# A change to a kernel

A Trainium2 kernel in raw Bass. Each change is traced through the code before it is run; then its result is given, and at the end why.

## The inputs

From the reference program:

~~~python
D_MODEL = 2048
BATCH = 1
SEQ = 256
DEPTH = 1
ATT_HEADS = 16
ATT_KV_HEADS = 2
HEAD_DIM = 64
ATT_WIDTH = ATT_HEADS * HEAD_DIM
KV_WIDTH = ATT_KV_HEADS * HEAD_DIM
GROUP = ATT_HEADS // ATT_KV_HEADS
WINDOW = 128
BLOCK = 128
ROT_DIM = HEAD_DIM // 4
ROPE_THETA = 500000.0
HG_HEADS = 8
HG_EXPAND = 128
HG_HEAD_V = 128
HG_F_WIDTH = HG_HEADS * HG_EXPAND
HG_V_WIDTH = HG_HEADS * HG_HEAD_V
CHUNK = 64
N_LB = DEPTH + 1
FFN_HIDDEN = ((8 * D_MODEL // 3 + 255) // 256) * 256
N_MOD = 6
IN_COLS = ATT_WIDTH + 2 * KV_WIDTH + 2 * HG_F_WIDTH + 2 * HG_V_WIDTH + 2 * D_MODEL
EPS = 1e-6
PLE_DIM = 256
ATT_HEAD_DIM = 64
ATT_WIDTH_2 = D_MODEL // 2
ATT_HEADS_2 = ATT_WIDTH_2 // ATT_HEAD_DIM
BAND_CHUNKS = 9
MAX_REL_DIST = 256
GLA_HEADS = 4
GLA_WIDTH = D_MODEL // 2
GLA_DV = GLA_WIDTH // GLA_HEADS
GLA_KEY_WIDTH = GLA_WIDTH // 2
GLA_DK = GLA_KEY_WIDTH // GLA_HEADS
GLA_GATE_RANK = 16
GLA_GATE_TAU = 16.0
MIX_WIDTH = ATT_WIDTH_2 + GLA_WIDTH
D_FF = 5632
CONV_WIDTH = 3
def setup_inputs(seed=0):
    out = dict(first_inputs(seed))
    for name, value in second_inputs(seed + 1).items():
        if name != "x":
            out[name + "_2"] = value
    return out
def setup_inputs(seed=0):
    import zlib
    import numpy as np
    out = dict(_drawn_inputs(seed))
    spreads = {}
    factors = {'attn_sinks': 2.68,
     'hg_lower_bounds': 3.502,
     'gla_norm_w_2': 3.563,
     'b_ffn_conv_2': 4.668,
     'norm_ple_w_2': 27.221,
     'att_rel_bias_2': 3.854}
    for name, (base, spread) in spreads.items():
        noise = np.random.default_rng([zlib.crc32(name.encode()), seed]).standard_normal(out[name].shape)
        drawn = base * np.exp(spread * noise) if base else spread * noise
        out[name] = __import__('jax').numpy.asarray(drawn.astype(out[name].dtype))
    for name, factor in factors.items():
        out[name] = (out[name] * factor).astype(out[name].dtype)
    return out
~~~

## The kernel

This version passes the check below. Parts that the changes do not touch are left out, as marked.

~~~python
from contextlib import ExitStack, contextmanager
import numpy as np
import concourse.bass as bass
from concourse import mybir
from concourse.alu_op_type import AluOpType as ALU
ACT = mybir.ActivationFunctionType
AX_X = mybir.AxisListType.X
F32 = mybir.dt.float32
F32R = mybir.dt.float32r
I32 = mybir.dt.int32
P = 128
TOK = 256
# ... lines 13 to 133 left out
        after = self.split_turn
# ... lines 135 to 138 left out
        return (self.split0 + i * self.split_turn + at, at % 4, after - at,
                2 * (self.n0 + i * self.turn + j) + h, b, h, full, self.units[j][3])
    def vector_items(self, i, idx):
        if idx >= len(self.halves):
            i, idx = i + 1, idx - len(self.halves)
        at = next(n for n, x in enumerate(self.items) if x[1:] == ("half", idx))
        found = []
        while True:
            number, kind, n = self.items[at]
            after = self.items[at + 1][0] if at + 1 < len(self.items) else 2 * self.turn
            found.append((kind, i, n, number, after - number))
            at += 1
            if at == len(self.items) or self.items[at][1] == "half":
                return found
    def mod_done(self, i, n):
        number = next(x[0] for x in self.items if x[1:] == ("mod", 4 * n + 3))
        return 8 + 2 * (self.n0 + i * self.turn) + number + 1
    def mod_sum(self, i, n):
        return self.mod_base // 4 + i * len(self.sums) + n
    def unit_number(self, i, j):
        return self.n0 + i * self.turn + j
    def done(self, i, g):
        g_, j, h, _ = self.halves[self.end[g] - 1]
        return 4 + self.split0 + i * self.split_turn + self.split_at[j] + h + 1
    def free(self, i, g):
        p = self.pair[g]
        return 1 + self.q0[p] + i * self.qper[p] + self.use[g]
    def freed(self, i, g):
        return self.free(i, g) + 1
class Plan:
    def __init__(self):
        self.n, self.split, self.fill, self.q, self.mod_units = 0, 0, [0] * 4, [0, 0], 0
        full = (KD, COLS)
        half = (ATT_W // P, COLS)
        self.first = Phase(self, 1, [full, full, (KD, 2 * KV_W), full], quarters=True)
        self.mix_in = Phase(self, 1, [None] * 4 + [full] * 7
                            + [full, half] * (2 * D // COLS) + [full] * (D // COLS),
                            mod=[0] * 4 + [2, 2, 2, 1, 1, 2, 2] + [0] * 4 + [2, 1] * 3
                            + [3, 1] * 3 + [4, 4, 4, 3])
        self.up1, self.down1 = [], []
        for _, n in FFN_PARTS:
            self.up1.append(Phase(self, n, [full, full]))
            self.down1.append(Phase(self, 2, [(4 * n, COLS), (4 * n, COLS)], mod=[0, 4]))
        self.mix_in2 = Phase(self, 1, [full] * 8 + [None] + [full] * 4
                             + [half] * (D // COLS))
        self.mix_out2 = Phase(self, D // COLS // 2, [half, half], pair0=1)
        self.proj = [Phase(self, 1, [(2 * PLE // P, COLS // 2)] * 2, pair0=1, tight=True)]
        self.up2, self.down2 = [], []
        for _, n in FFN_PARTS:
            self.up2.append(Phase(self, n, [full, full]))
            self.down2.append(Phase(self, 2, [(4 * n, COLS), (4 * n, COLS)]))
        self.proj.append(Phase(self, 1, [(2 * PLE // P, COLS // 2)] * 2, tight=True))
        self.ple = Phase(self, 1, [full] * (D // COLS))
ALL_BANKS = (1, 1, 1, 1)
SIDE = {
    (5, 0): [("rope", ALL_BANKS)],
    (5, 1): [("rope4", (1, 0, 0, 0))],
    (5, 2): [("attn0_s0", ALL_BANKS)],
    (6, 0): [("mod_in0", (0, 0, 0, 1))],
    (6, 1): [("attn0_t0", ALL_BANKS)],
    (6, 2): [("attn0_s1", ALL_BANKS)],
    (7, 0): [("attn0_v0", (1, 0, 0, 0))],
    (7, 1): [("attn0_t1", ALL_BANKS)],
    (7, 2): [("attn0_s2", ALL_BANKS)],
    (8, 0): [("attn0_v1", (1, 0, 0, 0))],
    (8, 1): [("attn0_t2", ALL_BANKS)],
    (8, 2): [("attn0_s3", ALL_BANKS)],
    (9, 0): [("attn0_v2", (1, 0, 0, 0)), ("mod_in1", (0, 0, 0, 1))],
    (9, 1): [("attn0_t3", ALL_BANKS)],
    (10, 0): [("attn0_v3", (1, 0, 0, 0))],
    (10, 1): [("att0", ALL_BANKS)],
    (10, 2): [("diag0", ALL_BANKS)],
    (11, 0): [("level0", ALL_BANKS)],
    (11, 1): [("mod_in2", (0, 0, 0, 1))],
    (11, 2): [("level1", ALL_BANKS)],
    (12, 1): [("level2", ALL_BANKS)],
    (13, 1): [("level3", ALL_BANKS)],
    (13, 2): [("level4", ALL_BANKS)],
    (15, 0): [("level5", ALL_BANKS)],
    (16, 1): [("rec0_k", ALL_BANKS)],
# ... lines 219 to 226 stand in the diff
    (25, 2): [("mod_in7", (0, 0, 0, 1))],
    (26, 0): [("merged_a", ALL_BANKS)],
    (26, 1): [("merged_b", (1, 1, 0, 0))],
    (27, 0): [("merged_c", (1, 1, 0, 0))],
    (27, 2): [("mod_in8", (0, 0, 0, 1))],
    (28, 1): [("mod_in9", (0, 0, 0, 1))],
    (29, 1): [("mod_in10", (0, 0, 0, 1))],
    (30, 1): [("mod_in11", (0, 0, 0, 1))],
}
LEVEL_EXP = {(10, 2): 0, (11, 0): 1, (11, 2): 2, (12, 1): 3, (13, 0): 4, (14, 0): 5}
LEVEL_FACTORS = {(10, 2): 0, (11, 1): 1, (12, 0): 2, (13, 0): 3, (13, 1): 4, (14, 1): 5}
LEVEL_GRAM = {(11, 0): 0, (11, 2): 1, (12, 1): 2, (13, 1): 3, (13, 2): 4, (15, 0): 5}
# ... lines 239 to 245 stand in the diff
    (2, 1): [("conv", ALL_BANKS)],
    (4, 0): [("low_rank", (0, 1, 0, 0))],
    (4, 2): [("attn1_s0", ALL_BANKS)],
    (5, 1): [("attn1_t0", ALL_BANKS)],
    (5, 2): [("attn1_s1", ALL_BANKS)],
    (6, 0): [("attn1_v0", (1, 0, 0, 0))],
    (6, 1): [("attn1_t1", ALL_BANKS)],
    (6, 2): [("attn1_s2", ALL_BANKS)],
    (7, 0): [("attn1_v1", (1, 0, 0, 0))],
    (7, 1): [("attn1_t2", ALL_BANKS)],
    (7, 2): [("attn1_s3", ALL_BANKS)],
    (9, 0): [("attn1_v2", (1, 0, 0, 0))],
    (9, 1): [("attn1_t3", ALL_BANKS)],
    (9, 2): [("gate", (1, 1, 0, 0))],
    (10, 0): [("attn1_v3", (1, 0, 0, 0))],
    (10, 1): [("att1", ALL_BANKS)],
    (11, 2): [("gla", (1, 1, 0, 0)), ("rec1_k", (0, 0, 1, 1))],
    (12, 1): [("ple", (1, 0, 0, 0))],
    (13, 0): [("rec1_u0", (1, 1, 0, 0)), ("rec1_u1", (0, 0, 1, 1))],
    (13, 1): [("rec1_u2", (1, 1, 0, 0))],
    (14, 0): [("rec1_o", ALL_BANKS)],
    (15, 1): [("heads1", ALL_BANKS)],
}
SCORES_2 = {(4, 2): 0, (5, 2): 1, (6, 2): 2, (7, 2): 3}
TURN_2 = {(5, 1): 0, (6, 1): 1, (7, 1): 2, (9, 1): 3}
VALUES_2 = {(6, 0): 0, (7, 0): 1, (9, 0): 2, (10, 0): 3}
def parts(phase, g):
    n = phase.end[g] - (phase.end[g - 1] if g else 0)
    return {8: [(0, 3), (3, 6), (6, 8)], 4: [(0, 2), (2, 4)], 0: []}[n]
def bank_uses(plan):
    uses = [("c", (1, 0, 0, 0)), ("norm0", (2, 2, 2, 2)), ("cols", (1, 0, 0, 0)), ("bias", (1, 0, 0, 0)),
            ("ada", (4, 0, 0, 0)), ("first_kv", (0, 1, 0, 0)), ("first_qh", (0, 0, 1, 1))]
    for at in sorted(SIDE):
        uses += SIDE[at]
    uses += [
        ("norm1", (2, 2, 2, 2)), ("up1_0", (FFN_PARTS[0][1],) * 4), ("mod_down0", (0, 0, 0, 2)),
        ("up1_1", (FFN_PARTS[1][1],) * 4), ("mod_down1", (0, 0, 0, 2)),
        ("norm2", (2, 2, 2, 2))]
    for at in sorted(SIDE_2):
        uses += SIDE_2[at]
    return uses + [
        ("norm3", (2, 2, 2, 2)), ("up2_0", (FFN_PARTS[0][1],) * 4),
        ("up2_1", (FFN_PARTS[1][1],) * 4),
        ("norm4", (2, 2, 2, 2))]
UNCOUNTED = ("first_kv", "first_qh", "up1_0", "up1_1", "up2_0", "up2_1")
def bank_bases(plan):
    at, full, base, full_base = [0] * 4, [0] * 4, {}, {}
    for name, uses in bank_uses(plan):
        base[name], full_base[name] = tuple(at), tuple(full)
        at = [a + u for a, u in zip(at, uses)]
        if name not in UNCOUNTED:
            full = [a + u for a, u in zip(full, uses)]
    return base, full_base
@contextmanager
def turns(eng, n, first=0):
    if n == first + 1:
        yield first
    else:
        with eng.Fori(first, n) as i:
            yield i
def build_program(nc, a, out):
    plan = Plan()
    bank0, bank_full0 = bank_bases(plan)
    with ExitStack() as ctx:
        def sb(name, shape, dt=F32):
            return ctx.enter_context(nc.sbuf_tensor(name, shape, dt))
        sems = {}
        def sem(name):
            if name not in sems:
                sems[name] = ctx.enter_context(nc.semaphore(name))
            return sems[name]
        X0 = -(-nc.sbuf_base // 32) * 32
        x = sb("x", [P, TT, D])
        tokbuf = sb("tokbuf", [P, TT, D])
        h_both = sb("h_both", [P, 2, KD, TOK], F32R)
        h_hi, h_lo = h_both[:, 0, :, :], h_both[:, 1, :, :]
        raw = sb("raw", [P, 4, KU, COLS])
        w_hi = sb("w_hi", [P, 4, 2, COLS], F32R)
        w_lo = sb("w_lo", [P, 4, 2, COLS], F32R)
        GATE0 = -(-nc.sbuf_base // 32) * 32
# ... lines 326 to 449 left out
        bank_full = [sem(f"bank_full{n}") for n in range(4)]
# ... lines 451 to 466 left out
        def filled(name, b, k=0):
            return bank_full0[name][b] + k + 1
# ... lines 469 to 478 left out
        def mod_bias_uses(ph, i, n):
            first, per = [0, 0], [0, 0]
            for other, *_ in MODS:
                now = [0, 0]
                for m in range(len(other.sums)):
                    now[mod_buffer(other, m)] += 1
                if other is ph:
                    per = now
                    break
                first = [f + other.iters * x for f, x in zip(first, now)]
            b = mod_buffer(ph, n)
            before = sum(mod_buffer(ph, m) == b for m in range(n))
            return first[b] + i * per[b] + before + 1
        def load_mod(sp, ph, i, j, q):
            n = q // 4
            place_ = mod_place(ph, n)
            g = mod_column(ph, i, n)
            if q % 4 == 0:
                s_ = ph.mod_sum(i, n) + 1 - ph.buffers
                if ph.iters > 1 or s_ > 0:
                    sp.wait_ge(sem("mod_summed"), s_)
                if ph.iters > 1:
                    sp.sem_inc(sem("slot_seen"), 1)
                b = mod_buffer(ph, n)
                sp.wait_ge(sem("mod_b_zero"), place_ + 1)
                sp.dma_start(mod_b[place_][0:1, b, :], a["b_ada"][:, bass.ds(g * COLS, COLS)]
                             ).then_inc(mod_b_full[b], 16)
            sp.wait_ge(split_lo, 2 * ph.unit_number(i, j) + 2)
            if ph.iters > 1:
                sp.sem_inc(sem("slot_seen"), 1)
            sp.dma_start(raw[:, j % 4], cut(w_ada, (q % 4) * KU, KU, g * COLS, COLS)
                         ).then_inc(raw_full[j % 4], 16)
        def add_mod(dve, ph, i, q, number, inc):
            n = q // 4
            place_ = mod_place(ph, n)
            j = number // 2
            acc = mod_acc[place_][:, mod_buffer(ph, n), :]
            done = 3 * (ph.mod_base + i * ph.mod_units + q)
            dve.wait_ge(raw_full[j % 4], 16 * (ph.fill0[j % 4] + i * ph.per[j % 4] + ph.occ[j] + 1))
            if q % 4 == 0:
                s_ = ph.mod_sum(i, n) + 1 - ph.buffers
                if ph.iters > 1 or s_ > 0:
                    dve.wait_ge(sem("mod_summed"), s_)
                dve.wait_ge(mod_b_full[mod_buffer(ph, n)], 16 * mod_bias_uses(ph, i, n))
            else:
                before = next(x[0] for x in ph.items if x[1:] == ("mod", q - 1))
                dve.wait_ge(split_lo, 8 + 2 * (ph.n0 + i * ph.turn) + before + 1)
            for k in range(KU):
                cc = cols[:, ROW["c"] + (q % 4) * KU + k:ROW["c"] + (q % 4) * KU + k + 1]
                if k:
                    dve.wait_ge(sem("mod_order"), done + k)
                start = mod_b[place_][:, mod_buffer(ph, n), :] if q % 4 == 0 and k == 0 else acc
                ins = nc.vector.scalar_tensor_tensor(acc, raw[:, j % 4, k, :], cc, start,
                                                     ALU.mult, ALU.add)
                if k < KU - 1:
                    ins.then_inc(sem("mod_order"), 1)
                else:
                    ins.then_inc(split_lo, inc)
        def sum_pe(pe, acc, o, as_rows):
            if as_rows:
                return pe.matmul(o, ones[:], acc, start=True, stop=True, skip_group_check=True)
            for f in range(4):
                part = slice(f * P, (f + 1) * P)
                mm = pe.matmul(o[:, f:f + 1], acc[:, part], ones[:, 0:1], start=(f == 0), stop=(f == 3),
                               skip_group_check=True)
            return mm
        def mod_bank(ph, i, n):
            name = mod_of(ph)
            if name == "mod_in":
                return f"mod_in{n}", 0
            return name, i * len(ph.sums) + n
        def mod_pe(pe, ph, i, g, only=None):
            for n, due in enumerate(ph.sums):
                if (due != g) if only is None else n != only:
                    continue
                place_ = mod_place(ph, n)
                b = mod_buffer(ph, n)
                stage, k = mod_bank(ph, i, n)
                pe.wait_ge(split_lo, ph.mod_done(i, n))
                pe.wait_ge(bank_free[3], fill(stage, 3, k))
# ... lines 559 to 572 stand in the diff
                else:
                    dst = gate_row[:, bass.ds((c % 4 + i) * COLS, COLS)]
                    ins = nc.vector.tensor_tensor(dst, dst, bank[:, 3, :], ALU.mult)
                ins.then_inc(bank_free[3], 1)
        def load_phase(sp, ph, source):
            with turns(sp, ph.iters) as i:
                for j, (g, k0, nk, ncol) in enumerate(ph.units):
                    if g == "mod":
                        load_mod(sp, ph, i, j, k0)
                        continue
                    sp.wait_ge(split_lo, 2 * ph.unit_number(i, j) + 2)
                    if ph.iters > 1:
                        sp.sem_inc(sem("slot_seen"), 1)
                    b = ph.buffer(j)
                    sp.dma_start(raw[:, b, 0:nk, 0:ncol], source(i, g, k0, nk, ncol)
                                 ).then_inc(raw_full[b], 16)
        def split_w_hi(act, ph, i, first, last):
            for idx in range(first, last):
                m, slot, inc, _, rs, h, full, ncol = ph.half(i, idx)
                act.wait_ge(raw_full[rs], full)
                act.wait_ge(w_used, m + 1)
                nc.scalar.activation(w_hi[:, slot, :, 0:ncol], raw[:, rs, 2 * h:2 * h + 2, 0:ncol],
                                     ACT.Copy).then_inc(split_hi, inc)
        def split_w_lo(dve, ph, i, first, last):
            for idx in range(first, last):
                m, slot, _, _, rs, h, full, ncol = ph.half(i, idx)
                for kind, turn, n, number, inc in ph.vector_items(i, idx):
                    if kind == "mod":
                        add_mod(dve, ph, turn, n, number, inc)
                        continue
                    dve.wait_ge(split_hi, m + 1)
                    nc.vector.tensor_tensor(w_lo[:, slot, :, 0:ncol],
                                            raw[:, rs, 2 * h:2 * h + 2, 0:ncol],
                                            w_hi[:, slot, :, 0:ncol].bitcast(F32),
                                            ALU.subtract).then_inc(split_lo, inc)
        def span(ph, g, final=False, part=None):
            first = (ph.end[g - 1] if g else 0) + 4
            last = ph.end[g] + 4
            if part is not None:
                first, last = first + part[0], first + part[1]
            if final:
                first, last = min(first, len(ph.halves)), min(last, len(ph.halves))
            return first, last
        def products(pe, ph, i, g, hi, lo, k_first=0, transposed=False, ready=None,
                     hidden=None, part=None):
            ps = psum[ph.pair[g]]
            start, stop = (ph.end[g - 1] if g else 0), ph.end[g]
            part = part or (0, stop - start)
            if part[0] == 0:
                pe.wait_ge(psum_free[ph.pair[g]], ph.free(i, g))
            for idx in range(start + part[0], start + part[1]):
                _, slot, inc, m, _, _, _, ncol = ph.half(i, idx)
                pe.wait_ge(split_lo, 8 + m + 1)
                if hidden and hidden[2] == 0 and idx % 2 == 0:
                    pe.wait_ge(hidden[0], hidden[1] + ph.halves[idx][3] // 4)
                if ready:
                    tile_ready(pe, ready, (k_first + ph.halves[idx][3]) // 2)
                for kk in range(2):
                    k = k_first + ph.halves[idx][3] + kk
                    first = idx == start and kk == 0
                    last = idx == stop - 1 and kk == 1
                    wh, wl = w_hi[:, slot, kk, :], w_lo[:, slot, kk, :]
                    if not transposed:
                        for t in range(TT):
                            o = ps[:, t, 0:ncol]
                            xh, xl = hi[:, k, t * P:(t + 1) * P], lo[:, k, t * P:(t + 1) * P]
                            pe.matmul(o, xh, wh[:, 0:ncol], start=first, stop=False,
                                      skip_group_check=True)
                            pe.matmul(o, xh, wl[:, 0:ncol], start=False, stop=False,
                                      skip_group_check=True)
                            mm = pe.matmul(o, xl, wh[:, 0:ncol], start=False, stop=last,
                                           skip_group_check=True)
                    else:
                        for f in range(-(-ncol // P)):
                            n = min(P, ncol - f * P)
                            o = ps[0:n, f // 2, (f % 2) * TOK:(f % 2 + 1) * TOK]
                            fh, fl = wh[:, f * P:f * P + n], wl[:, f * P:f * P + n]
                            pe.matmul(o, fh, hi[:, k, :], start=first and f % 2 == 0, stop=False,
                                      skip_group_check=True)
                            pe.matmul(o, fh, lo[:, k, :], start=False, stop=False,
# ... lines 653 to 696 left out
        def ada_dve(dve, q, u):
# ... lines 698 to 700 left out
            if u == 0 and q >= 2:
                dve.wait_ge(bank_full[0], filled("ada", 0, q - 2))
# ... lines 703 to 715 left out
        def first_h_dve(dve, chain, q):
            dve.wait_ge(bank_full[0], filled("ada", 0, q))
# ... lines 718 to 769 left out
        def transpose_pe(pe, stage, src, tiles, r=None, first=0):
            for b in range(tiles // 2):
                transpose_pair_pe(pe, stage, src, b, r, first)
        def transpose_pair_pe(pe, stage, src, b, r=None, first=0):
            pe.wait_ge(bank_free[b % 4], fill(stage, b % 4, b // 4))
# ... lines 775 to 784 left out
        def up_products(pe, ph, i, g, stage, ready=None, part=(0, 8)):
            region = pairs if g == 0 else bank
            if part[0] == 0:
# ... lines 788 to 790 left out
                if g:
                    for b in range(4):
                        pe.wait_ge(bank_free[b], fill(stage, b, i))
# ... lines 794 to 820 left out
        def normed_products(pe, ph, stage, r, transposed=False, up=None):
            for b in range(4):
                transpose_pair_pe(pe, stage, x, b, r)
            for h in range(KD // 2):
                if up:
                    up_products(pe, ph, 0, 0, up, ready=stage, part=(h, h + 1))
                else:
                    products(pe, ph, 0, 0, h_hi, h_lo, transposed=transposed, ready=stage, part=(h, h + 1))
                if h < 4:
                    transpose_pair_pe(pe, stage, x, 4 + h, r)
        def split_act(act, stage, hi, tiles, gain=None, shift=None, between=None, ahead=4):
            for b in range(tiles // 2):
                if between and b > ahead:
                    split_w_hi(act, between, 0, b - 1, b)
                if shift is not None:
                    act.wait_ge(sem(f"{stage}_scaled"), b + 1)
                    nc.scalar.activation(hi[:, 2 * b:2 * b + 2, :], tmp[:, b % 2, :, :], ACT.Copy
                                         ).then_inc(sem(f"{stage}_hi"), 1)
                    continue
                act.wait_ge(bank_full[b % 4], filled(stage, b % 4, b // 4))
                if gain is None:
                    nc.scalar.activation(hi[:, 2 * b:2 * b + 2, :],
                                         bank[:, b % 4, :].rearrange("p (k t) -> p k t", k=2),
                                         ACT.Copy).then_inc(sem(f"{stage}_hi"), 1)
                    continue
                for k in range(2):
                    f = 2 * b + k
                    nc.scalar.activation(hi[:, f, :], bank[:, b % 4, k * TOK:(k + 1) * TOK],
                                         ACT.Identity, scale=gain[:, f:f + 1]
                                         ).then_inc(sem(f"{stage}_hi"), 1)
            if between:
                split_w_hi(act, between, 0, 7, 8)
        def split_dve(dve, stage, hi, lo, tiles, gain=None, shift=None, between=None, ahead=4):
            def lower(b):
                dve.wait_ge(sem(f"{stage}_hi"), b + 1)
# ... lines 856 to 858 left out
            if shift is not None:
                for b in range(tiles // 2):
                    dve.wait_ge(bank_full[b % 4], filled(stage, b % 4, b // 4))
                    if b >= 2:
                        dve.wait_ge(bank_free[(b - 2) % 4], emptied(stage, (b - 2) % 4, (b - 2) // 4))
# ... lines 864 to 868 left out
                    ins.then_inc(sem(f"{stage}_scaled"), 1)
# ... lines 870 to 877 left out
            for b in range(tiles // 2):
                if between and b > ahead:
                    split_w_lo(dve, between, 0, b - 1, b)
                if gain is None:
                    dve.wait_ge(sem(f"{stage}_hi"), b + 1)
# ... lines 883 to 887 left out
                dve.wait_ge(sem(f"{stage}_hi"), 2 * b + 2)
# ... lines 889 to 896 left out
        def tile_ready(pe, stage, b):
            if isinstance(stage, list):
                stage, b = stage[b]
            pe.wait_ge(bank_free[b % 4], emptied(stage, b % 4, b // 4))
# ... lines 901 to 962 left out
        def softmax_dve(dve, chain, r, b, s, mask):
            if r == 1:
                dve.wait_ge(sem("toep_masked"), 1)
            for hh in range(4):
                h = 4 * b + hh
                dve.wait_ge(bank_full[hh], filled(f"attn{r}_s{b}", hh))
# ... lines 969 to 1001 left out
        def turn_act(act, r, b, p_):
            if b:
                act.wait_ge(bank_full[0], filled(f"attn{r}_v{b - 1}", 0))
            for hh in range(4):
                act.wait_ge(bank_full[hh], filled(f"attn{r}_t{b}", hh))
# ... lines 1007 to 1022 left out
        def values_dve(dve, chain, r, b):
# ... lines 1024 to 1028 left out
            dve.wait_ge(bank_full[0], filled(f"attn{r}_v{b}", 0))
# ... lines 1030 to 1087 left out
        def recurrence_keys_act(act, r):
            heads, dv, _, _, kt, _, _, _, sq = REC[r]
            for b in range(2 * heads // 4):
                o = KEY_BANK[r] + b
                act.wait_ge(bank_full[o], filled(f"rec{r}_k", o))
# ... lines 1093 to 1095 left out
        def recurrence_squares_act(act, r):
            for b in range(4):
                act.wait_ge(bank_full[b], filled(f"rec{r}_o", b))
            nc.scalar.activation(junk[:], bank[:].rearrange("p b c -> p (b c)"), ACT.Square
                                 ).then_inc(sem(f"rec{r}_sq"), 1)
        def recurrence_states_dve(dve, r, chunks):
            heads, dv, _, _, _, _, _, st, _ = REC[r]
            per_bank = COLS // dv
            for c in chunks:
                for n in range(2):
                    b = 2 * (c % 2) + n
                    dve.wait_ge(bank_full[b], filled(f"rec{r}_u{c}", b))
# ... lines 1108 to 1273 left out
        def _(act):
# ... lines 1275 to 1281 left out
            for b in range(KD // 2):
                act.wait_ge(bank_full[b % 4], filled("norm0", b % 4, b // 4))
# ... lines 1284 to 1324 left out
            for g in range(4, len(ph.groups)):
                for s, part in enumerate(parts(ph, g)):
# ... lines 1327 to 1373 left out
                    if at == (5, 0):
                        for b in range(4):
                            act.wait_ge(bank_full[b], filled("rope", b))
# ... lines 1377 to 1379 left out
                    if at == (5, 1):
                        act.wait_ge(bank_full[0], filled("rope4", 0))
# ... lines 1382 to 1399 left out
                    if at == (22, 0):
                        act.wait_ge(sem("mod_summed"), FIRST_PLACE)
# ... lines 1402 to 1454 left out
            for g in range(len(ph.groups)):
                for s, part in enumerate(parts(ph, g)):
# ... lines 1457 to 1475 left out
                    if at == (4, 1):
                        act.wait_ge(bank_full[1], filled("low_rank", 1))
                        nc.scalar.activation(gate_lr[:], bank[0:RANK, 1, 0:TOK], ACT.Copy).then_inc(bank_free[1], 1)
                    if g <= 12 and s == 2:
# ... lines 1480 to 1499 left out
                        else:
                            act.wait_ge(bank_full[3], filled("attn1_s3", 3))
                            nc.scalar.activation(vg[:, :, (g - 11) * COLS:(g - 10) * COLS], ps[:], ACT.Copy
                                                 ).then_inc(free, 1)
                    if at == (12, 0):
                        act.wait_ge(bank_full[1], filled("gate", 1))
# ... lines 1506 to 1626 left out
        def _(dve):
            chain = Chain(dve, "dve_order")
            dve.sem_inc(split_lo, 8)
            dve.sem_inc(psum_free[0], 1)
            dve.sem_inc(psum_free[1], 1)
            for b in range(4):
                dve.sem_inc(bank_free[b], 1)
            dve.sem_inc(sem("hid_product"), 1)
            dve.sem_inc(sem("conv_tap0"), 1)
            dve.sem_inc(sem("ada_used"), 4)
            dve.wait_ge(bank_full[0], filled("c", 0))
            nc.vector.tensor_copy(cols[:, 0:KD], bank[:, 0, 0:KD]).then_inc(bank_free[0], 1)
            dve.wait_ge(bank_free[0], emptied("c", 0))
            def late_columns_dve():
                dve.wait_ge(bank_full[0], filled("cols", 0))
                nc.vector.tensor_copy(cols[:, KD:N_ROWS], bank[:, 0, KD:N_ROWS]).then_inc(bank_free[0], 1)
                dve.wait_ge(bank_free[0], emptied("cols", 0))
                dve.wait_ge(bank_full[0], filled("bias", 0))
# ... lines 1645 to 1702 left out
            def pick(stage, sc, mask, nbanks):
                for b in range(nbanks):
                    dve.wait_ge(bank_full[b], filled(stage, b))
# ... lines 1706 to 1717 left out
            for g in range(4, len(ph.groups)):
                for s, part in enumerate(parts(ph, g)):
# ... lines 1720 to 1736 left out
                    if at in MOD_SUM:
                        mod_dve(dve, ph, 0, g, MOD_SUM[at])
# ... lines 1739 to 1815 left out
            dve.sem_inc(psum_free[pair], 1)
# ... lines 1817 to 1822 left out
            for part, (g0, n) in enumerate(FFN_PARTS):
                ph = plan.up1[part]
                def up1_dve(i, begun=0):
# ... lines 1826 to 1830 left out
                    for n_ in range(2):
                        dve.sem_inc(psum_free[n_], 1)
# ... lines 1833 to 1837 left out
                    for b in range(4):
                        dve.sem_inc(bank_free[b], 1)
# ... lines 1840 to 1888 left out
            for g in range(len(ph.groups)):
                for s, part in enumerate(parts(ph, g)):
# ... lines 1891 to 1901 left out
                    if at == (9, 2):
                        for f in range(GLA_H):
                            if f % 2 == 0:
                                dve.wait_ge(bank_full[f // 2], filled("gate", f // 2))
# ... lines 1906 to 1932 left out
                    if at == (2, 2):
                        for b in range(4):
                            dve.wait_ge(bank_full[b], filled("conv", b))
# ... lines 1936 to 1979 left out
            for part, (g0, n) in enumerate(FFN_PARTS):
                ph = plan.up2[part]
                def up2_dve(i, begun=0):
                    for g in range(2):
# ... lines 1984 to 1988 left out
                        if g == 0:
                            for n_ in range(2):
                                dve.sem_inc(psum_free[n_], 1)
                        else:
                            for b in range(4):
                                dve.sem_inc(bank_free[b], 1)
# ... lines 1995 to 2057 left out
        def _(pool):
            chain = Chain(pool, "pool_order")
            pool.sem_inc(sem("hid_lo"), 1)
            pool.sem_inc(sem("hid2_lo"), 1)
            pool.sem_inc(sem("hid_ready"), 1)
# ... lines 2063 to 2100 left out
            pool.sem_inc(sem("masks_ready"), 1)
# ... lines 2102 to 2195 left out
        def _(pe):
            pe.sem_inc(w_used, 4)
# ... lines 2198 to 2201 left out
            def gram(stage, stationary, moving, nbanks):
                for b in range(nbanks):
                    pe.wait_ge(bank_free[b], fill(stage, b))
# ... lines 2205 to 2233 left out
            for g in range(4, len(ph.groups)):
                for s, part in enumerate(parts(ph, g)):
# ... lines 2236 to 2259 left out
                    if at in MOD_SUM:
                        mod_pe(pe, ph, 0, g, MOD_SUM[at])
# ... lines 2262 to 2458 left out
~~~

## The check

Each version is built for the chip and then run in the instruction-level simulator with its race detector on. The run must end, and the outputs must be finite and agree with the reference within bounds. A version can fail by a data race, a semaphore race, a deadlock, NaN or inf, wrong values, a read of memory that it has not written, or a refusal by the build. The simulator fills memory that was never written with NaN and refuses most reads of bytes that still belong to an earlier tile.

## Change 1, to the kernel above

~~~diff
--- before.py
+++ after.py
@@ -219,8 +219,8 @@
     (17, 0): [("rec0_u0", (1, 1, 0, 0)), ("rec0_u1", (0, 0, 1, 1))],
     (17, 1): [("rec0_u2", (1, 1, 0, 0))],
     (17, 2): [("rec0_o", ALL_BANKS)],
+    (18, 2): [("mod_in3", (0, 0, 0, 1))],
     (19, 0): [("heads0", ALL_BANKS)],
-    (19, 2): [("mod_in3", (0, 0, 0, 1))],
     (20, 1): [("mod_in4", (0, 0, 0, 1))],
     (21, 2): [("mod_in5", (0, 0, 0, 1))],
     (23, 2): [("mod_in6", (0, 0, 0, 1))],
@@ -239,7 +239,7 @@
 SCORES = {(5, 2): 0, (6, 2): 1, (7, 2): 2, (8, 2): 3}
 TURN = {(6, 1): 0, (7, 1): 1, (8, 1): 2, (9, 1): 3}
 VALUES = {(7, 0): 0, (8, 0): 1, (9, 0): 2, (10, 0): 3}
-MOD_SUM = {(6, 0): 0, (9, 0): 1, (11, 1): 2, (19, 2): 3, (20, 1): 4, (21, 2): 5, (23, 2): 6, (25, 2): 7,
+MOD_SUM = {(6, 0): 0, (9, 0): 1, (11, 1): 2, (18, 2): 3, (20, 1): 4, (21, 2): 5, (23, 2): 6, (25, 2): 7,
            (27, 2): 8, (28, 1): 9, (29, 1): 10, (30, 1): 11}
 MERGED = [("merged_a", b) for b in range(4)] + [("merged_b", b) for b in range(2)] + [("merged_c", b) for b in range(2)]
 SIDE_2 = {
@@ -559,14 +559,13 @@
                 o = bank[:, 3, :]
                 sum_pe(pe, mod_acc[place_][:, b, :], o, not 12 <= MOD_COLUMNS[mod_of(ph)][n] < 20
                        ).then_inc(bank_full[3], 1)
-                pe.wait_ge(bank_full[3], filled(stage, 3, k))
-                pe.sem_inc(sem("mod_summed"), 1)
         def mod_dve(dve, ph, i, g, only=None):
             for n, due in enumerate(ph.sums):
                 if (due != g) if only is None else n != only:
                     continue
                 stage, k = mod_bank(ph, i, n)
                 dve.wait_ge(bank_full[3], filled(stage, 3, k))
+                dve.sem_inc(sem("mod_summed"), 1)
                 c = MOD_COLUMNS[mod_of(ph)][n]
                 if 12 <= c < 20:
                     ins = nc.vector.tensor_copy(mod_cols[:, 4 * c:4 * c + 4], bank[:, 3, 0:4])
~~~

### Trace

1. Inventory.
 - SIDE: the key of `mod_in3` (bank 3, one use) moves from (19,2) to (18,2), ahead of `heads0` at (19,0).
 - MOD_SUM: sum 3 moves from (19,2) to (18,2).
 - `mod_pe`: its own wait on `bank_full[3]` and its `sem_inc` of `mod_summed` go.
 - `mod_dve`: `mod_summed` is now incremented on the Vector queue after its wait on `bank_full[3]`.

2. The moved increment. The old one followed a wait for the matmul's completion. The new one follows `dve.wait_ge(bank_full[3], filled(stage, 3, k))`, and `bank_full[3]` is attached to that matmul. The Trainium skill's PSUM page says an update attached to an engine instruction fires on its completion. So when `mod_summed` rises, the accumulator has been read, and reuse of `mod_acc` is still guarded. This closes.

3. New self-dependence: `add_mod` on DVE waits for `mod_summed` when q % 4 == 0, and DVE now supplies it. Does each sum precede the add that needs it? The mod list by group is 2,2,2,1,1,2,2 for groups 4 to 10, zeros for 11 to 14, 2,1 three times for 15 to 20, 3,1 three times for 21 to 26, then 4,4,4,3. Cumulative counts are 12 after group 10, 14, 15, 17, 18, 20, 21 after groups 15 to 20, then 24, 25, 28, 29, 32, 33, 37, 41, 45, 48.
 `ph.buffers` is set in left-out lines; the two-entry lists suggest two. Then n=5 (q=20, in group 20) needs `mod_summed` >= 5+1-2 = 4, so sums 0 to 3. DVE runs four halves ahead, so q=20 can be reached during group 19, before or near the old place (19,2). That is a motive for the earlier key. Later, q=24 in group 22 needs sum 4 from (20,1), q=28 in group 24 needs sum 5 from (21,2), and q=44 in group 29 needs sum 9 from (28,1). With two buffers these sit in order.

4. Are sum 3's inputs complete by group 18? It needs q=15, the sixteenth mod unit, in group 17 (count 17 after it). The data would be there.

5. Does the place (18,2) exist? Both engines loop `for s, part in enumerate(parts(ph, g))`. `parts` maps 8 halves to three parts (s = 0,1,2) and 4 halves to two parts (s = 0,1). Groups of `mix_in`: 0 to 3 None, 4 to 10 full, then `[full, half] * (2 * D // COLS)`. With COLS = 512 (four 128-column pieces) that is eight pairs, 11 to 26, odd full and even half. Group 18 is half: `(ATT_W // P, COLS)` is 8 contraction tiles. A raw unit holds KU = 4 tiles (four q cover the 16 of D) and is split two tiles at a time, so group 18 has 2 units and 4 halves. Mod units are separate items and do not enter `end`: otherwise counts such as 9 would miss the dictionary {8, 4, 0}. Hence `parts` gives [(0,2),(2,4)], s = 0 and 1 only.
 The printed tables agree: even groups 12 to 26 carry only s 0 or 1, as (12,1), (16,1), (20,1), (26,1), while s = 2 appears at odd 11, 13, 17, 21, 23, 25.

6. So `if at in MOD_SUM` is never true for (18,2), on PE or on DVE. Sum 3 is never taken: no matmul for it, no `bank_full[3]`, no `bank_free[3]`, no `mod_summed`.

7. The counters still count it. `bank_bases` iterates `sorted(SIDE)` with no regard to whether a part exists, so bank 3's base for `heads0` includes one use by `mod_in3`. At (19,0) PE reaches the bank 3 part of `heads0`. A stage's fill waits for `bank_free[3]` to cover every counted earlier use; the body of `fill` is left out, but `filled` is `bank_full0[name][b] + k + 1`, and `bank_free` starts at 1. Only the earlier uses that ran have freed the bank, so the value is one short. Any later increment comes from a consumer of a fill that has not happened.

8. A second block of the same origin: DVE's add for n=5 needs `mod_summed` >= 4, but sums 0, 1 and 2 give 3, and sum 4 at (20,1) comes later in DVE's own queue and waits for bank 3 from the stalled PE. ACT's `mod_summed` wait at (22,0) also cannot be met if it requires sums past 3.

9. Weighing: the increment move is ordered, but the chosen place is absent from a two-part group, so the shortage in steps 7 and 8 is certain on every schedule. No output is produced before the engines stop. The forecast is a hang around group 19.

Verdict before the run: it deadlocks (chance of passing: 3 in 100).

### Result

The version deadlocked.

~~~text
DeadlockException: Deadlock detected!
simulate(): machine quiescent with 45 timeline(s) still parked — deadlock:
  core 0 I-12281: parked on SemWait { wait: SyncWait { sync_type: semaphore, id: 116, ant_name: Some("bank_free3"), wait_mode: sem_ge_imm, wait_value: Some(28), wait_reg: None }, receive_overhead_ns: 29 }
  core 0 I-12
~~~

## Trying a fix

Steps 5 to 7 found it. I-12281 parks on `bank_free3` for 28: initial 1 plus 27 printed bank-3 uses before `heads0`, including `mod_in3`, which never runs and leaves 27. The message is cut after a second "I-12". Place (18,1) exists and keeps sum 3 before `heads0`.

~~~diff
--- before.py
+++ after.py
@@ -220,5 +220,5 @@
     (17, 1): [("rec0_u2", (1, 1, 0, 0))],
     (17, 2): [("rec0_o", ALL_BANKS)],
-    (18, 2): [("mod_in3", (0, 0, 0, 1))],
+    (18, 1): [("mod_in3", (0, 0, 0, 1))],
     (19, 0): [("heads0", ALL_BANKS)],
     (20, 1): [("mod_in4", (0, 0, 0, 1))],
@@ -240,5 +240,5 @@
 TURN = {(6, 1): 0, (7, 1): 1, (8, 1): 2, (9, 1): 3}
 VALUES = {(7, 0): 0, (8, 0): 1, (9, 0): 2, (10, 0): 3}
-MOD_SUM = {(6, 0): 0, (9, 0): 1, (11, 1): 2, (18, 2): 3, (20, 1): 4, (21, 2): 5, (23, 2): 6, (25, 2): 7,
+MOD_SUM = {(6, 0): 0, (9, 0): 1, (11, 1): 2, (18, 1): 3, (20, 1): 4, (21, 2): 5, (23, 2): 6, (25, 2): 7,
            (27, 2): 8, (28, 1): 9, (29, 1): 10, (30, 1): 11}
 MERGED = [("merged_a", b) for b in range(4)] + [("merged_b", b) for b in range(2)] + [("merged_c", b) for b in range(2)]
~~~

Both engines reach (18,1), so the counted use runs and frees bank 3 before `heads0`; Vector raises `mod_summed` before the n=5 add in group 20. The main risk is a left-out place: if Vector drains `rec0_o` only after its sum at (18,1), both engines wait in a ring. A drain at (17,2) or (18,0) is likelier. A hidden wait in the later `mod_down` phases is a smaller risk. Chance of passing: 72 in 100.

The patched version passed the check.

The run passed, though not on a chip. It bears out that `(18, 1)` exists on both engines and that bank 3 is free for sum 3 there. The patch cures the fault: the increment stays in `mod_dve`, and sum 3 still comes before its old place. It gives up only the exact part that the change named. The forecast's drain places for `rec0_o` were a guess at left-out lines; the pass excludes the feared ring but does not show which place it is.

## Why change 1 failed

A schedule key has an effect only if the loops produce it, while `bank_bases` counts each entry of `sorted(SIDE)`, produced or not. That rule comes from `parts` and from `bank_uses`, which lists the sorted entries for `bank_bases`. Before the change the key was `(19, 2)`, and group 19 is a full group with three parts, so the counted use also ran. A chip would hang too: no instruction supplies the missing increment, and the Trainium skill's page on debugging hangs lists unsatisfiable semaphore waits as a cause.

The trace in hindsight. The forecast was right. Step 5 decided it, and steps 6 and 7 carried it to the bank count. Step 5 took KU, COLS and the make-up of `end` by inference, step 7 the body of `fill`, and step 3 the value of `ph.buffers`. Step 8's second block, on `mod_summed`, comes from the same missing sum and rests on that value; the printed message does not show it. The patched version keeps the increment in `mod_dve`, and its pass agrees with step 2 for the simulator.

To carry over. When a change moves an entry in a schedule keyed by (group, part), check that the loop really produces that key for a group of that size, because a base count built by sorting the table includes entries that never run.
